# A change to a kernel

A Trainium2 kernel in raw Bass for eight cores. Each change is traced through the code before it is run; then its result is given, and at the end why.

## The inputs

From the reference program:

~~~python
D_MODEL = 1024
BATCH = 1
SEQ = 1024
DEPTH = 1
D_MIX = D_MODEL
ATTN_HEADS = 8
HEAD_DIM = 64
D_ATTN = ATTN_HEADS * HEAD_DIM
D_CONV = D_MIX - D_ATTN
CONV_GROUPS = 8
CONV_K = 31
DILATED_PATTERNS = ((128, 1), (512, 4), (2048, 16))
BLK = 128
D_FF = 2816
D_IN = 3 * D_ATTN + 2 * D_CONV
EPS = 1e-6
kernel_name = "hybrid_dilated_attn_conformer_conv_macaron"
_drawn_inputs = setup_inputs
def setup_inputs(seed: int = 0) -> dict:
    key = jax.random.key(seed)
    ks = jax.random.split(key, 20)
    L = DEPTH
    def nrm(k, shape, scale):
        return jax.random.normal(k, shape, jnp.float32) * scale
    def gain(k, shape):
        return 1.0 + 0.02 * jax.random.normal(k, shape, jnp.float32)
    return {
        "x": jax.random.normal(ks[0], (BATCH, SEQ, D_MODEL), jnp.float32),
        "ffn1_norm": gain(ks[1], (L, D_MODEL)),
        "ffn1_w_gate": nrm(ks[2], (L, D_MODEL, D_FF), D_MODEL ** -0.5),
        "ffn1_w_up": nrm(ks[3], (L, D_MODEL, D_FF), D_MODEL ** -0.5),
        "ffn1_w_down": nrm(ks[4], (L, D_FF, D_MODEL), D_FF ** -0.5),
        "mix_norm": gain(ks[5], (L, D_MODEL)),
        "w_in": nrm(ks[6], (L, D_MODEL, D_IN), D_MODEL ** -0.5),
        "q_norm": gain(ks[7], (L, HEAD_DIM)),
        "k_norm": gain(ks[8], (L, HEAD_DIM)),
        "conv_w": nrm(ks[9], (L, CONV_K, D_CONV), CONV_K ** -0.5),
        "conv_b": nrm(ks[10], (L, D_CONV), 0.02),
        "conv_ln_g": gain(ks[11], (L, D_CONV)),
        "conv_ln_b": nrm(ks[12], (L, D_CONV), 0.02),
        "w_out": nrm(ks[13], (L, D_MIX, D_MODEL), D_MIX ** -0.5),
        "ffn2_norm": gain(ks[14], (L, D_MODEL)),
        "ffn2_w_gate": nrm(ks[15], (L, D_MODEL, D_FF), D_MODEL ** -0.5),
        "ffn2_w_up": nrm(ks[16], (L, D_MODEL, D_FF), D_MODEL ** -0.5),
        "ffn2_w_down": nrm(ks[17], (L, D_FF, D_MODEL), D_FF ** -0.5),
    }
def setup_inputs(seed=0):
    import zlib
    import numpy as np
    out = dict(_drawn_inputs(seed))
    spreads = {}
    factors = {'ffn1_norm': 6.081,
     'mix_norm': 5.854,
     'q_norm': 8.0,
     'k_norm': 8.0,
     'conv_b': 29.312,
     'conv_ln_g': 47.432,
     'conv_ln_b': 56.912,
     'ffn2_norm': 7.826}
    for name, (base, spread) in spreads.items():
        noise = np.random.default_rng([zlib.crc32(name.encode()), seed]).standard_normal(out[name].shape)
        drawn = base * np.exp(spread * noise) if base else spread * noise
        out[name] = __import__('jax').numpy.asarray(drawn.astype(out[name].dtype))
    for name, factor in factors.items():
        out[name] = (out[name] * factor).astype(out[name].dtype)
    return out
~~~

## The kernel

This version passes the check below. Parts that the changes do not touch are left out, as marked.

~~~python
import concourse.bass as bass
from concourse import mybir
from contextlib import ExitStack
F32 = mybir.dt.float32
F32R = mybir.dt.float32r
ALU = mybir.AluOpType
ACT = mybir.ActivationFunctionType
AX = mybir.AxisListType
SBUF = 16512
P = 128
CORES = 8
D = 1024
SEQ = 1024
DT = D // P
FF = 2816
FT = FF // P
CHUNKS = FT // 2
HEADS, DH = 8, 64
# ... lines 19 to 39 left out
UNIT = 1024
FRONT, BACK = slice(0, UNIT // 2), slice(UNIT // 2, UNIT)
# ... lines 42 to 51 left out
    return U_FFN2 + (j if c == 0 else 6 * c - 2 + j)
def split_before(c):
    return min(max(6 * c + 5, 10), 6 * CHUNKS)
def next_units(c):
    return range(U_FFN2 + split_before(c), U_FFN2 + split_before(c + 1))
def down_unit(c, f):
# ... lines 58 to 70 stand in the diff
def pair_slot(k):
    return 2 * (k % 2)
# ... lines 73 to 79 stand in the diff
    return len(PRODUCTS) * (k - PLAIN) + PRODUCTS.index(name) + 1
def product_bank(k, name):
    return (product_count(k, name) - 1) % 4
def read_count(k, name):
    return len(READS) * (k - PLAIN) + READS.index(name) + 1
def down_order():
    order = []
    for c in range(CHUNKS):
        if c in (0, CHUNKS - 1):
            order += [(c, d, t) for t in range(2) for d in range(DT)]
        else:
            order += [(c, 4 * h + i, t) for h in range(2) for t in range(2) for i in range(4)]
# ... lines 92 to 112 stand in the diff
    return {block: n + 1 for n, block in enumerate(order)}
HI, LO = block_hi_order(), block_lo_order()
LANE_GATE, LANE_UP, LANE_HALF = 0, 2, 4
RAW_BASE = [16 * CHUNKS] * 2 + [16 + 32 * (CHUNKS - 1)] * 2 + [32 * len(range(i, FT, 3)) for i in range(3)] + [0] * 5
def half_done(j):
# ... lines 118 to 127 stand in the diff
H_UNIT = [3, 4, 0, 1, 2]
R_H, R_TMP = RAW, RAW + len(H_UNIT)
R_PLACE, IN_PLACE = R_TMP + 1, 2
RAW_SLOTS, SPLIT_SLOTS = R_PLACE + IN_PLACE, SPLIT + KH_FREED + XH_FREED
SPLIT_ORDER = [0, 3, 1, 2, 4, 5, 7, 6]
FREED_ORDER = ([SPLIT] + [SPLIT_ORDER[(U_WO - U_CONV + i) % SPLIT] for i in range(6)]
# ... lines 134 to 137 left out
def slot_tables():
    raw, split = [], []
    for n in range(UNITS):
# ... lines 141 to 144 left out
        elif m < 0:
# ... lines 146 to 173 left out
def build(nc, xT, stream, smalls, cols_in, ident_in, table_in, out):
    ctx = ExitStack()
    with ctx:
# ... lines 177 to 186 left out
        bh = at(101376, "bh", [P, BLOCKS, BLOCK], F32R)
        bl = at(138240, "bl", [P, BLOCKS, BLOCK], F32R)
        br = at(138240, "br", [P, BLOCKS, BLOCK])
# ... lines 190 to 225 left out
        def two(buf, slot):
            return buf[:, slot:slot + 2, :].rearrange("p a n -> p (a n)")
# ... lines 228 to 235 left out
        def raw_buf(n):
            r = RAW_OF[n]
            if r >= R_PLACE:
                return two(br, 2 * SPLIT_OF[n])
# ... lines 240 to 288 left out
        block_hi = sem("block_hi")
        block_lo = sem("block_lo")
        sums = sem("sums")
        t_raw = sem("t_raw")
        t1_diff = sem("t1_diff")
        products = sem("products")
# ... lines 295 to 298 left out
        act_lo = sem("act_lo")
        raw_in = [sem(f"raw_in{r}") for r in range(RAW_SLOTS)]
# ... lines 301 to 303 left out
        norms = {ph: {k: sem(f"{ph}_{k}") for k in
                      ("sq", "acc", "stat", "root", "inv", "kept", "spread", "scale", "along", "hi", "lo0", "lo1")}
                 for ph in ("ffn1", "proj")}
        g_done = [sem(f"g_done{t}") for t in range(2)]
        u_done = [sem(f"u_done{t}") for t in range(2)]
        g_read = [sem(f"g_read{t}") for t in range(2)]
        g_silu = [sem(f"g_silu{t}") for t in range(2)]
        g_scaled = [sem(f"g_scaled{t}") for t in range(2)]
        u_read = [sem(f"u_read{t}") for t in range(2)]
# ... lines 313 to 352 left out
        def wait_raw(eng, n):
            eng.wait_ge(raw_in[RAW_OF[n]], RAW_BASE[RAW_OF[n]] + 16 * sum(RAW_OF[m] == RAW_OF[n] for m in range(U_CONV, n + 1)))
        def wait_used(eng, n):
            if n < U_Q:
                eng.wait_ge(ca_done if n % 2 != U_CONV % 2 else cg_done, (n - U_CONV) // 2 + 1)
            elif n < U_K:
                eng.wait_ge(qs["done"], 1)
            elif n < U_V:
                eng.wait_ge(ks["done"], 2 * (n - U_K) + 2)
            elif n < U_WO:
                eng.wait_ge(v_done, KT)
            elif n < U_FFN2:
# ... lines 365 to 376 left out
        def add_squares(eng, ph, t, tiles=range(1, DT)):
            m, total, square = norms[ph], acc[ph][:, t, :], squares[ph]
# ... lines 379 to 389 left out
        def wait_gate_in(eng, k):
            eng.wait_ge(raw_in[LANE_GATE + k % 2], 16 * (k // 2 + 1))
        def wait_up_in(eng, k):
            eng.wait_ge(raw_in[LANE_UP + k % 2], 16 + 32 * (k // 2))
        @block.sync
        def _(sp):
            def load_unit(n):
                before = last_before(RAW_OF, n)
                if before is not None:
                    wait_lo(sp, before)
                elif RAW_OF[n] == R_TMP:
                    sp.wait_ge(ks["stat"], PAIRS)
                    sp.wait_ge(qs["lo"], 1)
                elif n >= U_FFN2:
                    sp.wait_ge(t_done, probs_before(RAW_OF[n]))
                elif n < U_CONV + IN_PLACE:
                    wait_product(sp, FT - 2, ("P2", "P7")[n - U_CONV])
                else:
                    wait_product(sp, FT - 1, "P4")
                sp.dma_start(raw_buf(n), stream[n, :, :]).then_inc(raw_in[RAW_OF[n]], 16)
            def load_a21(k):
                if k >= PLAIN + 2:
# ... lines 412 to 418 stand in the diff
                    wait_product(sp, k - 2, "P4")
                sp.dma_start(br[:, a22_slot(k), :], stream[gate_unit(k) + 1, :, BACK]).then_inc(raw_in[LANE_UP + k % 2], 16)
            def load_pair(k):
# ... lines 422 to 432 stand in the diff
            for n in range(2):
                sp.dma_start(br[:, UNIT_SLOT[n], :], stream[n, :, FRONT]).then_inc(front_in[n], 16)
            for t in range(2):
                for d in range(0, DT, 2):
                    if t == 0 and d == DT // 2:
                        for n in range(2):
                            sp.dma_start(br[:, UNIT_SLOT[n] + 1, :], stream[n, :, BACK]).then_inc(raw_in[(LANE_GATE, LANE_UP)[n]], 16)
                    sp.dma_start(h[:, d:d + 2, th(t)], xT[:, d:d + 2, th(t)]).then_inc(x_in[t][d // 2], 16)
                if t == 0:
                    sp.dma_start(cols[:, :], cols_in).then_inc(c_in, 16)
# ... lines 443 to 448 stand in the diff
                load_a21(k)
# ... lines 450 to 455 stand in the diff
                load_a22(k)
                load_half(k - 2)
            load_half(FT - 2)
            load_half(FT - 1)
            for n in range(U_CONV, UNITS):
                load_unit(n)
            for c in range(2):
                sp.wait_ge(out_ready, c + 1)
                sp.dma_start(out[:, c * 512:(c + 1) * 512], hq[:, c * 512:(c + 1) * 512]).then_inc(stored, 16)
            sp.wait_ge(stored, 32)
        @block.gpsimd
        def _(pool):
            def lo_part(n):
                pool.wait_ge(w_hi, n - U_CONV + 1)
                pool.tensor_tensor(split_buf(n, False), raw_buf(n), split_buf(n, True).bitcast(F32),
                                   ALU.subtract).then_inc(w_lo["pool"], 1)
            for k in range(PLAIN):
                for t in range(2):
                    pool.wait_ge(norms["ffn1"]["along"], t + 1)
                    pool.wait_ge(g_silu[t], k + 1)
                    pool.tensor_tensor(tmp[:, t, :], tmp[:, t, :], along[:, t, :], ALU.mult).then_inc(g_scaled[t], 1)
            pool.wait_ge(norms["proj"]["acc"], 14)
            lo_part(U_CONV + 6)
            lo_part(U_CONV + 7)
            for p in range(PAIRS):
                pool.wait_ge(norms["proj"]["along"], 1)
# ... lines 482 to 493 left out
        def _(act):
            def hi_part(n):
# ... lines 496 to 499 left out
                elif SPLIT_OF[n] > SPLIT:
                    act.wait_ge(o_done, PAIRS)
                elif n >= U_FFN2:
                    act.wait_ge(s_done, HEADS)
                elif n < U_CONV + IN_PLACE:
                    wait_product(act, FT - 2, ("P2", "P7")[n - U_CONV])
                elif n < U_CONV + 6:
                    wait_product(act, FT - 1, "P4")
                else:
                    act.wait_ge(down_done, half_done(FT - 3) if n == U_CONV + 6 else 16 * CHUNKS)
                nc.scalar.activation(split_buf(n, True), raw_buf(n), ACT.Copy).then_inc(w_hi, 1)
            def norm_hi(ph, t, d):
                m = norms[ph]
# ... lines 513 to 518 left out
                nc.scalar.activation(out_hi, h[:, d, th(t)], ACT.Copy, scale=consts[:, g:g + 1]).then_inc(m["hi"], 1)
            def square(ph, t, d):
                m = norms[ph]
# ... lines 522 to 526 left out
            def norm_root(ph, t):
                m, c = norms[ph], norm_columns(ph, t)
                act.wait_ge(m["stat"], t + 1)
                nc.scalar.activation(sm[:, c], ps[:, STAT_BANK[ph], c], ACT.Sqrt, bias=eps_col[:, 0:1]).then_inc(m["root"], 1)
            def norm_spread(ph, t):
                m = norms[ph]
                act.wait_ge(m["kept" if ph == "ffn1" else "inv"], t + 1)
                nc.scalar.activation((spread1 if ph == "ffn1" else spread)[:, t * 384:t * 384 + 384].rearrange("p (b c) -> p b c", c=P),
                                     sm[:, 3 * t:3 * t + 3].unsqueeze(2).to_broadcast([P, 3, P]), ACT.Copy).then_inc(m["spread"], 1)
            def norm_along(ph, t):
                m = norms[ph]
                act.wait_ge(m["scale"], t + 1)
                if ph == "proj":
                    act.wait_ge(g_scaled[t], 2 * FT - PLAIN)
                nc.scalar.activation(along[:, t, :], ps[:, SCALE_BANK[ph][t], 0:HALF], ACT.Copy).then_inc(m["along"], 1)
            act.wait_ge(const_ready, 1)
            nc.scalar.activation(eps_col[:, 1:2], eps_col[:, 0:1], ACT.Sqrt)
            for n in range(2):
                act.wait_ge(front_in[n], 16)
                nc.scalar.activation(bh[:, UNIT_SLOT[n], :], br[:, UNIT_SLOT[n], :], ACT.Copy).then_inc(block_hi, 1)
            act.wait_ge(g_in, 16)
            for d in range(DT):
                if d == 4:
                    for n in range(2):
                        act.wait_ge(raw_in[(LANE_GATE, LANE_UP)[n]], 16)
                        nc.scalar.activation(bh[:, UNIT_SLOT[n] + 1, :], br[:, UNIT_SLOT[n] + 1, :], ACT.Copy).then_inc(block_hi, 1)
# ... lines 553 to 556 left out
            for n in (2, 3):
                act.wait_ge(raw_in[(LANE_GATE, LANE_UP)[n % 2] + 1], 16)
                nc.scalar.activation(two(bh, UNIT_SLOT[n]), two(br, UNIT_SLOT[n]), ACT.Copy).then_inc(block_hi, 1)
            def silu_plain(k, t):
                act.wait_ge(g_read[t], k + 1)
                nc.scalar.activation(tmp[:, t, :], tmp[:, t, :], ACT.Silu).then_inc(g_silu[t], 1)
            def gate_hi_plain(k, t):
                act.wait_ge(u_read[t], k + 1)
                nc.scalar.activation(gated_hi(k, t), tmp[:, 2 + t, :], ACT.Copy).then_inc(act_hi, 1)
            def pair_hi(k):
                wait_gate_in(act, k)
                nc.scalar.activation(two(bh, pair_slot(k)), two(br, pair_slot(k)), ACT.Copy).then_inc(block_hi, 1)
            def a22_hi(k):
                wait_up_in(act, k)
                nc.scalar.activation(bh[:, a22_slot(k), :], br[:, a22_slot(k), :], ACT.Copy).then_inc(block_hi, 1)
            def sums_hi(k, group):
                first = {"s12": "S2", "s34": "S3"}[group]
                act.wait_ge(sums, 4 * (k - PLAIN) + {"s12": 2, "s34": 4}[group])
                nc.scalar.activation(two(bh, sum_slot(k, first)), two(br, sum_slot(k, first)), ACT.Copy).then_inc(block_hi, 1)
            def half_hi(j):
                act.wait_ge(raw_in[LANE_HALF + j % 3], 32 * (j // 3 + 1))
                nc.scalar.activation(two(bh, half_slot(j)), two(br, half_slot(j)), ACT.Copy).then_inc(block_hi, 1)
            def turned_hi_x(i, done):
                if i == X_T3:
                    act.wait_ge(norms["ffn1"]["acc"], 14)
                if i == X_T4:
                    act.wait_ge(norms["ffn1"]["stat"], 2)
# ... lines 584 to 589 stand in the diff
            norm_spread("ffn1", 0)
            square("ffn1", 1, 2)
            square("ffn1", 1, 3)
            norm_along("ffn1", 0)
            silu_plain(0, 0)
            for d in range(4, DT):
                square("ffn1", 1, d)
# ... lines 597 to 616 stand in the diff
            for k in range(PLAIN, FT):
                n = k - PLAIN + 1
                wait_product(act, k, "P1")
                if k == PLAIN:
                    act.wait_ge(act_lo, 2 * PLAIN)
                else:
                    act.wait_ge(gate_done, n - 1)
                nc.scalar.activation(tmp[:, 0, :], ps[:, product_bank(k, "P1"), 0:HALF], ACT.Copy).then_inc(p1_read, 1)
# ... lines 625 to 632 stand in the diff
                else:
                    half_hi(k)
                    hi_part(U_CONV)
                    hi_part(U_CONV + 1)
                for t in (1, 0):
                    act.wait_ge(g_scaled[t], 2 * k - PLAIN + 1)
# ... lines 639 to 642 left out
                nc.scalar.activation(kh[:, k % 4, :], kraw[:, k % 4, :], ACT.Copy).then_inc(act_hi, 1)
# ... lines 644 to 657 left out
            for p in range(PAIRS):
# ... lines 659 to 670 left out
                if p == 1:
                    norm_along("proj", 1)
                    act.wait_ge(hq_turned, 1)
                    act.wait_ge(norms["proj"]["acc"], 14)
                    nc.scalar.activation(hq[:, :], flat(ps, 4, D), ACT.Copy).then_inc(hq_ready, 1)
# ... lines 676 to 688 left out
            def k_spread(j):
# ... lines 690 to 694 left out
                nc.scalar.activation(spread[:, :].rearrange("p (b c) -> p b c", c=DH),
                                     sm[:, k_columns(j)].unsqueeze(2).to_broadcast([P, 2 * KT, DH]), ACT.Copy).then_inc(ks["spread"], 1)
            def k_hi(j):
                act.wait_ge(ks["norm"], j + 1)
                nc.scalar.activation(kh[:, j, :], h[:, j, :], ACT.Copy).then_inc(ks["hi"], 1)
            def v_out(n):
# ... lines 701 to 703 left out
                nc.scalar.activation(value_out(i, True), ps[rows, V_BANKS[n], :].rearrange("p (a n) -> p a n", n=P),
                                     ACT.Copy, scale=sm[rows, S_ROWS + i:S_ROWS + i + 1]).then_inc(v_hi, 1)
            def exponent(n):
                act.wait_ge(s_masked, n + 1)
                nc.scalar.activation(probs(n), probs(n), ACT.Exp, bias=sm[:, S_MAX + n:S_MAX + n + 1], scale=-1.0,
                                     accum_out=sm[:, S_SUM + n:S_SUM + n + 1]).then_inc(s_exp, 1)
            act.wait_ge(qs["done"], 1)
            act.wait_ge(norms["proj"]["inv"], 2)
            nc.scalar.activation(flat(tmp, 2, ATT), ps[:, 4, :], ACT.Square, scale=sm[:, S_ROWS + KT:S_ROWS + KT + 1]).then_inc(qs["sq"], 1)
# ... lines 713 to 715 left out
            nc.scalar.activation(sm[:, S_Q:S_Q + HEADS], sm[:, S_Q:S_Q + HEADS], ACT.Sqrt, bias=eps_col[:, 0:1],
                                 scale=1.0 / DH).then_inc(qs["root"], 1)
# ... lines 718 to 720 left out
            nc.scalar.activation(qh[:, :, :].rearrange("p a n -> p (a n)"), flat(tmp, 2, ATT), ACT.Copy).then_inc(qs["hi"], 1)
# ... lines 722 to 772 left out
            def gain_hi(d):
# ... lines 774 to 777 left out
                nc.scalar.activation(mh[:, d, :], gain_in(d), ACT.Copy, scale=consts[:, g:g + 1]).then_inc(n3["hi"], 1)
# ... lines 779 to 787 left out
            nc.scalar.activation(sm[:, S_N3 + 3:S_N3 + 4], sm[:, S_N3 + 2:S_N3 + 3], ACT.Sqrt, bias=eps_col[:, 0:1],
                                 scale=1.0 / D).then_inc(n3["root"], 1)
            def turned_hi(c):
# ... lines 791 to 793 left out
                nc.scalar.activation(qh[:, 2 * (c % 2):2 * (c % 2) + 2, :].rearrange("p a n -> p (a n)"),
                                     ps[:, 2 + c % 2, 0:256], ACT.Copy).then_inc(f2["hi"], 1)
            for c in range(CHUNKS):
# ... lines 797 to 807 left out
                nc.scalar.activation(ysq[:, 2 * (c % 2):2 * (c % 2) + 2, :].rearrange("p a n -> p (a n)"),
                                     ps[:, c % 2, 0:256], ACT.Silu, scale=sm[:, S_N3 + 4:S_N3 + 5]).then_inc(f2["silu"], 1)
            turned_hi(CHUNKS - 1)
        @block.vector
        def _(dve):
            def lo_part(n):
# ... lines 814 to 816 left out
                nc.vector.tensor_tensor(split_buf(n, False), raw_buf(n), split_buf(n, True).bitcast(F32),
                                        ALU.subtract).then_inc(w_lo["dve"], 1)
            def inverse(ph, t):
                m = norms[ph]
# ... lines 821 to 827 left out
            def norm_lo(ph, t, d):
                m, g = norms[ph], C_G[ph] + d
# ... lines 830 to 832 left out
                nc.vector.scalar_tensor_tensor(out=out_lo, in0=h[:, d, th(t)], scalar=consts[:, g:g + 1],
                                               in1=out_hi.bitcast(F32), op0=ALU.mult, op1=ALU.subtract).then_inc(m[f"lo{t}"], 1)
            nc.vector.memset(eps_col[:, 0:1], EPS).then_inc(const_ready, 1)
            nc.vector.memset(ones[:, :], 1.0 / ATT).then_inc(const_ready, 1)
            for n in range(2):
                s = UNIT_SLOT[n]
                dve.wait_ge(block_hi, HI["front", n])
                nc.vector.tensor_tensor(bl[:, s, :], br[:, s, :], bh[:, s, :].bitcast(F32), ALU.subtract).then_inc(block_lo, 1)
            dve.wait_ge(g_in, 16)
            for d in range(DT):
                if d == 4:
                    for n in range(2):
                        s = UNIT_SLOT[n] + 1
                        dve.wait_ge(block_hi, HI["back", n])
                        nc.vector.tensor_tensor(bl[:, s, :], br[:, s, :], bh[:, s, :].bitcast(F32), ALU.subtract).then_inc(block_lo, 1)
# ... lines 848 to 852 left out
            for n in (2, 3):
                s = UNIT_SLOT[n]
                dve.wait_ge(block_hi, HI["unit", n])
                nc.vector.tensor_tensor(two(bl, s), two(br, s), two(bh, s).bitcast(F32), ALU.subtract).then_inc(block_lo, 1)
            inverse("ffn1", 0)
            nc.vector.tensor_scalar(negqg[:, :], consts[:, C_QG:C_QG + 1], -(DH ** -0.5), None, ALU.mult)
            def scaled_gate(k, t):
                dve.wait_ge(norms["ffn1"]["along"], t + 1)
                dve.wait_ge(g_done[t], k + 1)
                if k:
                    dve.wait_ge(u_read[t], k)
                nc.vector.tensor_tensor(tmp[:, t, :], ps[:, 2 * t, 0:HALF], along[:, t, :], ALU.mult).then_inc(g_read[t], 1)
            def gate_product(k, t):
                dve.wait_ge(g_scaled[t], k + 1)
                dve.wait_ge(u_done[t], k + 1)
                if k:
                    dve.wait_ge(act_lo, 2 * (k - 1) + t + 1)
                nc.vector.tensor_tensor(tmp[:, 2 + t, :], tmp[:, t, :], ps[:, 2 * t + 1, 0:HALF], ALU.mult).then_inc(u_read[t], 1)
            def gated_rest(k, t):
                dve.wait_ge(act_hi, 2 * k + t + 1)
                nc.vector.tensor_tensor(gated_lo(k, t), tmp[:, 2 + t, :], gated_hi(k, t).bitcast(F32), ALU.subtract).then_inc(act_lo, 1)
# ... lines 874 to 878 left out
            def key_difference():
                nc.vector.tensor_tensor(xraw[:, X_T1, :, :], h[:, 0:4, th(1)], h[:, 0:4, th(0)], ALU.subtract).then_inc(t1_diff, 1)
            def key_gain():
                dve.wait_ge(t1_diff, 1)
                for d in range(4):
                    g = C_G["ffn1"] + d
                    nc.vector.tensor_scalar(xraw[:, X_T1, d, :], xraw[:, X_T1, d, :], consts[:, g:g + 1], None, ALU.mult).then_inc(t_raw, 1)
            def key_sum(i, minus, first, t):
                for d in range(4):
                    g = C_G["ffn1"] + first + d
                    dve.wait_ge(t_raw, (0 if i == X_T2 else 4) + d + 1)
                    nc.vector.scalar_tensor_tensor(out=xraw[:, i, d, :], in0=h[:, first + d, th(t)], scalar=consts[:, g:g + 1],
# ... lines 891 to 903 stand in the diff
                wait_gate_in(dve, k)
                dve.wait_ge(sums, 4 * (k - PLAIN) + 1)
                nc.vector.tensor_tensor(s2, s1, a11, ALU.subtract).then_inc(sums, 1)
# ... lines 907 to 914 stand in the diff
                dve.wait_ge(sums, 4 * (k - PLAIN) + 2)
                nc.vector.tensor_tensor(s4, a12, s2, ALU.subtract).then_inc(sums, 1)
            def pair_lo(k):
                s = pair_slot(k)
                dve.wait_ge(block_hi, HI["pair", k])
                dve.wait_ge(sums, 4 * (k - PLAIN) + 4)
                nc.vector.tensor_tensor(two(bl, s), two(br, s), two(bh, s).bitcast(F32), ALU.subtract).then_inc(block_lo, 1)
            def a22_lo(k):
                s = a22_slot(k)
                dve.wait_ge(block_hi, HI["a22", k])
                dve.wait_ge(sums, 4 * (k - PLAIN) + 4)
                nc.vector.tensor_tensor(bl[:, s, :], br[:, s, :], bh[:, s, :].bitcast(F32), ALU.subtract).then_inc(block_lo, 1)
            def sums_lo(k, group):
                s = sum_slot(k, {"s12": "S2", "s34": "S3"}[group])
                dve.wait_ge(block_hi, HI[group, k])
                dve.wait_ge(sums, 4 * (k - PLAIN) + 4)
                nc.vector.tensor_tensor(two(bl, s), two(br, s), two(bh, s).bitcast(F32), ALU.subtract).then_inc(block_lo, 1)
            def half_lo(j):
                s = half_slot(j)
                dve.wait_ge(block_hi, HI["half", j])
                nc.vector.tensor_tensor(two(bl, s), two(br, s), two(bh, s).bitcast(F32), ALU.subtract).then_inc(block_lo, 1)
# ... lines 936 to 941 stand in the diff
            gate_product(0, 0)
            scaled_gate(1, 0)
# ... lines 944 to 977 stand in the diff
                bank = {name: ps[:, product_bank(k, name), 0:HALF] for name in PRODUCTS}
                wait_product(dve, k, "P6")
                dve.wait_ge(p1_read, n)
                if k > PLAIN:
                    dve.wait_ge(gate_done, n - 1)
                nc.vector.tensor_tensor(near_up, near_gate, bank["P6"], ALU.add).then_inc(product_read, 1)
                for q in parts[0]:
                    add_down(q)
                if k > PLAIN:
# ... lines 987 to 994 stand in the diff
                if new:
                    s3_s4(k + 1)
# ... lines 997 to 1005 stand in the diff
                for q in parts[1]:
                    add_down(q)
                wait_read(dve, k, "G1")
                nc.vector.tensor_tensor(far_gate, far_gate, along[:, 1, :], ALU.mult).then_inc(g_scaled[1], 1)
                if new:
                    sums_lo(k + 1, "s12")
                else:
                    half_lo(k)
# ... lines 1014 to 1017 left out
                if new:
                    sums_lo(k + 1, "s34")
# ... lines 1020 to 1030 left out
                if new:
                    a22_lo(k + 1)
# ... lines 1033 to 1039 left out
                wait_read(dve, k, "U0")
                if k >= 4:
                    dve.wait_ge(down_done, 16 * (k // 2 - 1))
                else:
                    dve.wait_ge(u_done[1], PLAIN)
                nc.vector.tensor_tensor(kraw[:, k % 4, :], flat(tmp, 0, KEYS), flat(tmp, 2, KEYS), ALU.mult).then_inc(gate_done, 1)
# ... lines 1046 to 1053 stand in the diff
                    act_rest(k)
                    for q in parts[3][2:]:
                        add_down(q)
            for q in range(16):
                add_down(16 * (CHUNKS - 1) + q)
                if 3 <= q < 3 + DT:
# ... lines 1060 to 1069 left out
            def conv_gate(p):
                dve.wait_ge(norms["proj"]["along"], 1)
# ... lines 1072 to 1088 left out
            def k_copy(j):
                dve.wait_ge(norms["proj"]["along"], 2)
# ... lines 1091 to 1094 left out
            def linear_unit(p):
                dve.wait_ge(sig_scaled, p + 1)
                dve.wait_ge(ca_done, p + 1)
                if p == 1:
                    dve.wait_ge(norms["proj"]["scale"], 2)
# ... lines 1100 to 1140 left out
            def k_lo(j):
                dve.wait_ge(ks["hi"], j + 1)
                nc.vector.tensor_tensor(kl[:, j, :], h[:, j, :], kh[:, j, :].bitcast(F32), ALU.subtract).then_inc(ks["lo"], 1)
            def v_rest(n):
# ... lines 1145 to 1147 left out
                nc.vector.scalar_tensor_tensor(out=value_out(i, False), in0=ps[rows, V_BANKS[n], :].rearrange("p (a n) -> p a n", n=P),
                                               scalar=sm[rows, S_ROWS + i:S_ROWS + i + 1], in1=value_out(i, True).bitcast(F32),
                                               op0=ALU.mult, op1=ALU.subtract).then_inc(v_lo, 1)
# ... lines 1151 to 1210 left out
            def head_lo(n):
# ... lines 1212 to 1214 left out
                nc.vector.tensor_tensor(ml[rows, p, :], ps[rows, 6 + p % 2, e * P:(e + 1) * P], mh[rows, p, :].bitcast(F32),
                                        ALU.subtract).then_inc(o_lo, 1)
# ... lines 1217 to 1223 left out
            for d in range(DT):
                dve.wait_ge(n3["hi"], d + 1)
                g = C_G["ffn2"] + d
                nc.vector.scalar_tensor_tensor(out=ml[:, d, :], in0=gain_in(d), scalar=consts[:, g:g + 1], in1=mh[:, d, :].bitcast(F32),
                                               op0=ALU.mult, op1=ALU.subtract).then_inc(n3["lo"], 1)
# ... lines 1229 to 1234 left out
            def turned_lo(c):
                s = slice(2 * (c % 2), 2 * (c % 2) + 2)
                dve.wait_ge(f2["hi"], c + 1)
                nc.vector.tensor_tensor(ql[:, s, :].rearrange("p a n -> p (a n)"), ps[:, 2 + c % 2, 0:256],
                                        qh[:, s, :].rearrange("p a n -> p (a n)").bitcast(F32), ALU.subtract).then_inc(f2["lo"], 1)
# ... lines 1240 to 1260 left out
        def _(pe):
# ... lines 1262 to 1265 left out
            def norm_stats(ph, t):
                m, bank = norms[ph], STAT_BANK[ph]
                pe.wait_ge(m["acc"], 7 * (t + 1))
                for b, o in enumerate(BOFF):
                    mm = nc.tensor.matmul(ps[:, bank, 3 * t + b:3 * t + b + 1], acc[ph][:, t, o:o + P], cols[:, 0:1], start=True, stop=True)
                if ph == "proj" and t == 1:
                    for b, o in enumerate(KOFF):
# ... lines 1273 to 1275 left out
            def norm_scales(ph, t):
                m = norms[ph]
                pe.wait_ge(m["spread"], t + 1)
                for b, o in enumerate(BOFF):
                    mm = nc.tensor.transpose(ps[:, SCALE_BANK[ph][t], o:o + P], (spread1 if ph == "ffn1" else spread)[:, t * 384 + b * P:t * 384 + (b + 1) * P], ident[:, :])
                mm.then_inc(m["scale"], 1)
# ... lines 1282 to 1290 left out
            def plain(n, t, d):
                s = slice(d % 4 * P, (d % 4 + 1) * P)
                slot = UNIT_SLOT[n] + d // 4
                return three(ps[:, 2 * t + n % 2, 0:HALF], bh[:, slot, s], bl[:, slot, s], x_plain(d, t, True), x_plain(d, t, False),
                             d == 0, d == DT - 1)
            pe.wait_ge(block_lo, LO["front", 1])
            for t in range(2):
                for d in range(DT):
                    if t == 0 and d == DT // 2:
                        pe.wait_ge(block_lo, LO["back", 1])
                    pe.wait_ge(norms["ffn1"][f"lo{t}"], d + 1)
                    for g in range(2):
                        mm = plain(g, t, d)
                        if d == DT - 1:
                            mm.then_inc((g_done if g == 0 else u_done)[t], 1)
# ... lines 1306 to 1310 left out
            for t in range(2):
                pe.wait_ge(g_read[t], 1)
                pe.wait_ge(block_lo, LO["unit", 2])
                for d in range(DT):
                    mm = plain(2, t, d)
                mm.then_inc(g_done[t], 1)
                if t == 0:
                    norm_stats("ffn1", 1)
                pe.wait_ge(u_read[t], 1)
                pe.wait_ge(block_lo, LO["unit", 3])
                for d in range(DT):
                    if t == 0 and d == DT // 2:
# ... lines 1323 to 1334 stand in the diff
                    pe.wait_ge(down_added, q - 3)
                for f in range(2):
                    slot = half_slot(j) + f
                    mm = three(ps[:, 4 + q % 4, 0:HALF], bh[:, slot, s], bl[:, slot, s], gated_hi(2 * c + f, t), gated_lo(2 * c + f, t),
                               f == 0, f == 1)
                mm.then_inc(down_done, 1)
            def product(k, name, slot, x):
                before = product_count(k, name) - 4
                if before <= 0:
                    pe.wait_ge((g_read[0], u_read[0], g_read[1], u_read[1])[before + 3], PLAIN)
# ... lines 1345 to 1350 left out
                if k == PLAIN and x >= X_T1:
                    pe.wait_ge(block_lo, LO["key", x])
                for d in range(4):
                    s = slice(d * P, (d + 1) * P)
                    mm = three(ps[:, product_bank(k, name), 0:HALF], bh[:, slot, s], bl[:, slot, s], xoh[:, x, d, :], xol[:, x, d, :],
# ... lines 1356 to 1359 left out
            for k in range(PLAIN, FT):
                parts = down_parts(k)
                pe.wait_ge(block_lo, LO["pair", k])
                product(k, "P1", pair_slot(k), X_B11)
                pe.wait_ge(block_lo, LO["s12", k])
                product(k, "P6", sum_slot(k, "S2"), X_T2)
                for q in parts[0]:
                    down(q)
                product(k, "P5", sum_slot(k, "S1"), X_T1)
                pe.wait_ge(block_lo, LO["s34", k])
                product(k, "P3", sum_slot(k, "S4"), X_B22)
# ... lines 1371 to 1373 left out
                product(k, "P7", sum_slot(k, "S3"), X_T3)
                for q in parts[2]:
                    down(q)
                pe.wait_ge(block_lo, LO["a22", k])
                product(k, "P4", a22_slot(k), X_T4)
# ... lines 1379 to 1383 left out
            for p in range(PAIRS):
# ... lines 1385 to 1388 left out
                if p == 0:
                    for d in range(DT):
                        pe.wait_ge(norms["proj"]["lo0"], d + 1)
# ... lines 1392 to 1402 left out
                else:
# ... lines 1404 to 1407 left out
                    if p == 2:
                        pe.wait_ge(norms["proj"]["along"], 1)
# ... lines 1410 to 1423 left out
            def k_tile(j):
# ... lines 1425 to 1430 left out
                pe.wait_ge(norms["proj"]["lo1"], 8)
# ... lines 1432 to 1438 left out
            def k_stats(j):
                pe.wait_ge(ks["sq"], j + 1)
                for b, o in enumerate(KOFF):
# ... lines 1442 to 1618 left out
def kernel(**inputs):
# ... lines 1620 to 1645 left out
    stream = np.ascontiguousarray(np.stack(units))
# ... lines 1647 to 1658 left out
    for core in range(CORES):
# ... lines 1660 to 1685 left out
    for core in range(CORES):
        res[0, queries[core]] = r.results[core]["out"]
    return res
~~~

## The check

Each version is built for the chip and then run in the instruction-level simulator with its race detector on. The run must end, and the outputs must be finite and agree with the reference within bounds. A version can fail by a data race, a semaphore race, a deadlock, NaN or inf, wrong values, a read of memory that it has not written, or a refusal by the build. The simulator fills memory that was never written with NaN and refuses most reads of bytes that still belong to an earlier tile. The race detector takes semaphore waits and drains, with what follows from them, as order. Queue order serves between TensorE's matmuls and transposes, except in the row-tile case below; on another engine it does not order a compute instruction's write after an earlier compute instruction's read, whatever the distance. It also counts as data races, when nothing orders them, two engines on one PSUM bank and 32-partition quadrant, reads included; two matmuls from different row tiles of one tiling mode into one bank and quadrant; and two Pool instructions in which different Q7 cores both read or both write the same 16 partitions, the cores being counted from each operand's start partition. A wait on an engine's compute instruction covers its earlier compute instructions. Most reads of SBUF or PSUM bytes last written under another tensor's name are refused, padding included.

## Change 1, to the kernel above

~~~diff
--- before.py
+++ after.py
@@ -58,13 +58,13 @@
     return U_FFN2 + (6 * c + 8 + f if c < CHUNKS - 1 else 6 * CHUNKS - 2 + f)
 RAW, SPLIT = 4, 8
 KH_FREED, XH_FREED = 2, 5
-PLAIN = 2
+PLAIN = 3
 PRODUCTS = ("P1", "P6", "P5", "P3", "P2", "P7", "P4")
 READS = ("V", "V2", "G1", "G0", "W", "U1", "U0")
 LAST_READ = {"P6": "V", "P2": "G0", "P5": "V2", "P7": "U1", "P3": "G1", "P4": "U0"}
 BLOCK = UNIT // 2
 BLOCKS = 18
-UNIT_SLOT = (0, 2, 6, 8)
+UNIT_SLOT = (0, 2, 6, 8, 0, 16)
 X_B11, X_B21, X_B22, X_T1, X_T2, X_T3, X_T4 = range(7)
 def gate_unit(k):
     return 6 * (k // 2) + 2 * (k % 2)
@@ -73,7 +73,7 @@
 def a22_slot(k):
     return 4 + k % 2
 def sum_slot(k, i):
-    return 6 + (4 * (k - PLAIN) + 4 + ("S2", "S1", "S3", "S4").index(i)) % 6
+    return 6 + (4 * (k - PLAIN) + 2 + ("S2", "S1", "S3", "S4").index(i)) % 6
 def half_slot(j):
     return 12 + 2 * (j % 3)
 def product_count(k, name):
@@ -92,21 +92,21 @@
     return order
 DOWN_ORDER = down_order()
 def block_hi_order():
-    order = [("front", 0), ("front", 1), ("back", 0), ("back", 1), ("unit", 2), ("unit", 3), ("half", 0), ("half", 1), ("key", X_T2),
-             ("key", X_T1), ("pair", PLAIN), ("s12", PLAIN), ("s34", PLAIN), ("key", X_T3), ("key", X_T4), ("a22", PLAIN)]
+    order = [("front", 0), ("front", 1), ("back", 0), ("back", 1), ("unit", 2), ("unit", 3), ("unit", 4), ("unit", 5), ("key", X_T2),
+             ("half", 0), ("key", X_T1), ("half", 1), ("pair", PLAIN), ("s12", PLAIN), ("s34", PLAIN), ("key", X_T3), ("key", X_T4),
+             ("a22", PLAIN)]
     for k in range(PLAIN, FT):
         new = k + 1 < FT
         order += [("pair", k + 1), ("a22", k + 1)] if new else []
-        order += [("half", k - 1)] if k > PLAIN else []
+        order += [("half", k - 1)]
         order += [("s12", k + 1), ("s34", k + 1)] if new else [("half", k)]
     return {block: n + 1 for n, block in enumerate(order)}
 def block_lo_order():
-    order = [("front", 0), ("front", 1), ("back", 0), ("back", 1), ("unit", 2), ("unit", 3), ("half", 0), ("half", 1), ("key", X_T2),
-             ("pair", PLAIN), ("s12", PLAIN), ("key", X_T1), ("s34", PLAIN)]
+    order = [("front", 0), ("front", 1), ("back", 0), ("back", 1), ("unit", 2), ("unit", 3), ("unit", 4), ("unit", 5), ("half", 0),
+             ("half", 1), ("key", X_T2), ("pair", PLAIN), ("s12", PLAIN), ("key", X_T1), ("s34", PLAIN), ("key", X_T3), ("key", X_T4),
+             ("a22", PLAIN)]
     for k in range(PLAIN, FT):
-        if k == PLAIN:
-            order += [("key", X_T3), ("pair", k + 1), ("key", X_T4), ("a22", k), ("s12", k + 1), ("s34", k + 1), ("a22", k + 1)]
-        elif k + 1 < FT:
+        if k + 1 < FT:
             order += [("pair", k + 1), ("s12", k + 1), ("s34", k + 1), ("a22", k + 1), ("half", k - 1)]
         else:
             order += [("half", k - 1), ("half", k)]
@@ -118,10 +118,10 @@
     c, h = divmod(j, 2)
     return 16 * (c + 1) if c in (0, CHUNKS - 1) else 16 * c + 8 * h + 8
 def down_parts(k):
-    if k < PLAIN + 2:
+    if k < 4:
         return [range(0)] * 4
     first, parts = 16 * (k // 2 - 1) + 8 * (k % 2), []
-    for n in (0, 0, 4, 4) if k == PLAIN + 2 else (0, 1, 2, 5) if k == FT - 1 else (3, 3, 2, 0) if k % 2 else (0, 2, 3, 3):
+    for n in (0, 0, 4, 4) if k == 4 else (0, 1, 2, 5) if k == FT - 1 else (3, 3, 2, 0) if k % 2 else (0, 2, 3, 3):
         parts.append(range(first, first + n))
         first += n
     return parts
@@ -412,7 +412,7 @@
                     sp.wait_ge(sums, 4 * (k - 2 - PLAIN) + 3)
                     sp.wait_ge(block_hi, HI["a22", k - 2])
                 else:
-                    sp.wait_ge(block_hi, HI["unit", 3] if k % 2 else HI["back", 1])
+                    sp.wait_ge(block_hi, HI["unit", 3 if k % 2 else 5])
                 sp.dma_start(a21[:, k % 2, :], stream[gate_unit(k) + 1, :, FRONT]).then_inc(raw_in[LANE_UP + k % 2], 16)
             def load_a22(k):
                 if k >= PLAIN + 2:
@@ -422,11 +422,13 @@
                 if k >= PLAIN + 2:
                     wait_product(sp, k - 2, "P2")
                 else:
-                    sp.wait_ge((g_done, u_done)[k % 2][1], 1)
+                    sp.wait_ge((g_done, u_done)[k % 2][1], PLAIN if k > PLAIN else 1)
                 sp.dma_start(two(br, pair_slot(k)), stream[gate_unit(k), :, :]).then_inc(raw_in[LANE_GATE + k % 2], 16)
             def load_half(j):
                 if j >= 3:
                     sp.wait_ge(down_done, half_done(j - 3))
+                elif j == 2:
+                    sp.wait_ge(u_done[1], PLAIN)
                 for f in range(2):
                     sp.dma_start(br[:, half_slot(j) + f, :], stream[6 * (j // 2) + 4 + f, :, BACK if j % 2 else FRONT]).then_inc(raw_in[LANE_HALF + j % 3], 16)
             sp.dma_start(consts[:, :], smalls).then_inc(g_in, 16)
@@ -443,6 +445,11 @@
                     sp.dma_start(ident[:, :], ident_in).then_inc(c_in, 16)
             for n in (2, 3):
                 sp.dma_start(two(br, UNIT_SLOT[n]), stream[n, :, :]).then_inc(raw_in[(LANE_GATE, LANE_UP)[n % 2] + 1], 16)
+            sp.wait_ge(block_hi, HI["back", 1])
+            for i, part in enumerate((FRONT, BACK)):
+                sp.dma_start(br[:, UNIT_SLOT[5] + i, :], stream[gate_unit(2) + 1, :, part]).then_inc(raw_in[LANE_UP], 16)
+            sp.wait_ge(g_done[1], 1)
+            sp.dma_start(two(br, UNIT_SLOT[4]), stream[gate_unit(2), :, :]).then_inc(raw_in[LANE_GATE], 16)
             load_half(0)
             load_half(1)
             for k in (PLAIN, PLAIN + 1):
@@ -450,6 +457,7 @@
                 load_a22(k)
             load_pair(PLAIN)
             load_pair(PLAIN + 1)
+            load_half(2)
             for k in range(PLAIN + 2, FT):
                 load_a21(k)
                 load_pair(k)
@@ -584,6 +592,14 @@
                 act.wait_ge(*done)
                 nc.scalar.activation(xoh[:, i, :, :].rearrange("p a n -> p (a n)"), xraw[:, i, :, :].rearrange("p a n -> p (a n)"),
                                      ACT.Copy).then_inc(block_hi, 1)
+            def unit_hi(n):
+                if n == 4:
+                    act.wait_ge(g_done[1], 1)
+                    wait_gate_in(act, 2)
+                else:
+                    act.wait_ge(norms["ffn1"]["scale"], 2)
+                    wait_up_in(act, 2)
+                nc.scalar.activation(two(bh, UNIT_SLOT[n]), two(br, UNIT_SLOT[n]), ACT.Copy).then_inc(block_hi, 1)
             norm_root("ffn1", 0)
             square("ffn1", 1, 0)
             square("ffn1", 1, 1)
@@ -597,20 +613,27 @@
             norm_root("ffn1", 1)
             gate_hi_plain(0, 0)
             norm_spread("ffn1", 1)
-            half_hi(0)
+            unit_hi(4)
             norm_along("ffn1", 1)
             silu_plain(0, 1)
             silu_plain(1, 0)
-            half_hi(1)
-            turned_hi_x(X_T2, (t_raw, 8))
+            unit_hi(5)
             gate_hi_plain(0, 1)
             gate_hi_plain(1, 0)
             silu_plain(1, 1)
+            turned_hi_x(X_T2, (t_raw, 8))
+            half_hi(0)
+            gate_hi_plain(1, 1)
+            silu_plain(2, 0)
             turned_hi_x(X_T1, (t_raw, 4))
-            gate_hi_plain(1, 1)
+            half_hi(1)
             pair_hi(PLAIN)
+            silu_plain(2, 1)
             sums_hi(PLAIN, "s12")
             sums_hi(PLAIN, "s34")
+            act.wait_ge(u_done[1], PLAIN)
+            gate_hi_plain(2, 0)
+            gate_hi_plain(2, 1)
             turned_hi_x(X_T3, (t_raw, 12))
             turned_hi_x(X_T4, (t_raw, 16))
             a22_hi(PLAIN)
@@ -625,8 +648,7 @@
                 if k + 1 < FT:
                     pair_hi(k + 1)
                     a22_hi(k + 1)
-                if k > PLAIN:
-                    half_hi(k - 1)
+                half_hi(k - 1)
                 if k + 1 < FT:
                     sums_hi(k + 1, "s12")
                     sums_hi(k + 1, "s34")
@@ -891,13 +913,14 @@
                                                    in1=xraw[:, minus, d, :], op0=ALU.mult, op1=ALU.subtract).then_inc(t_raw, 1)
             def key_lo(i):
                 dve.wait_ge(block_hi, HI["key", i])
+                dve.wait_ge(t_raw, 16)
                 nc.vector.tensor_tensor(xol[:, i, :, :].rearrange("p a n -> p (a n)"), xraw[:, i, :, :].rearrange("p a n -> p (a n)"),
                                         xoh[:, i, :, :].rearrange("p a n -> p (a n)").bitcast(F32), ALU.subtract).then_inc(block_lo, 1)
             def s1_s2(k):
                 if k > PLAIN + 1:
                     wait_product(dve, k - 2, "P7")
-                elif k > PLAIN:
-                    dve.wait_ge(u_done[1], PLAIN)
+                else:
+                    dve.wait_ge(u_done[1], 2)
                 wait_up_in(dve, k)
                 s1, s2, a11 = br[:, sum_slot(k, "S1"), :], br[:, sum_slot(k, "S2"), :], br[:, pair_slot(k), :]
                 nc.vector.tensor_tensor(s1, a21[:, k % 2, :], br[:, a22_slot(k), :], ALU.add).then_inc(sums, 1)
@@ -907,8 +930,6 @@
             def s3_s4(k):
                 if k > PLAIN:
                     wait_product(dve, k - 1, "P5")
-                else:
-                    dve.wait_ge(g_done[1], PLAIN)
                 s2, s3, s4 = br[:, sum_slot(k, "S2"), :], br[:, sum_slot(k, "S3"), :], br[:, sum_slot(k, "S4"), :]
                 a11, a12 = br[:, pair_slot(k), :], br[:, pair_slot(k) + 1, :]
                 nc.vector.tensor_tensor(s3, a21[:, k % 2, :], a11, ALU.subtract).then_inc(sums, 1)
@@ -936,6 +957,10 @@
             def act_rest(k):
                 dve.wait_ge(act_hi, PLAIN + k + 1)
                 nc.vector.tensor_tensor(kl[:, k % 4, :], kraw[:, k % 4, :], kh[:, k % 4, :].bitcast(F32), ALU.subtract).then_inc(act_lo, 1)
+            def unit_lo(n):
+                slot = UNIT_SLOT[n]
+                dve.wait_ge(block_hi, HI["unit", n])
+                nc.vector.tensor_tensor(two(bl, slot), two(br, slot), two(bh, slot).bitcast(F32), ALU.subtract).then_inc(block_lo, 1)
             key_difference()
             scaled_gate(0, 0)
             add_squares(dve, "ffn1", 1)
@@ -944,34 +969,44 @@
             inverse("ffn1", 1)
             gated_rest(0, 0)
             key_gain()
-            half_lo(0)
             scaled_gate(0, 1)
+            unit_lo(4)
             key_sum(X_T2, X_T1, 4, 1)
             gate_product(0, 1)
             gate_product(1, 0)
-            half_lo(1)
+            unit_lo(5)
             gated_rest(0, 1)
             scaled_gate(1, 1)
             gated_rest(1, 0)
             key_sum(X_T3, X_T2, 0, 0)
+            gate_product(1, 1)
+            scaled_gate(2, 0)
+            half_lo(0)
+            gated_rest(1, 1)
             key_sum(X_T4, X_T2, 4, 0)
-            gate_product(1, 1)
-            gated_rest(1, 1)
+            gate_product(2, 0)
+            half_lo(1)
+            key_lo(X_T2)
+            s1_s2(PLAIN)
+            scaled_gate(2, 1)
+            s3_s4(PLAIN)
+            pair_lo(PLAIN)
+            sums_lo(PLAIN, "s12")
+            gate_product(2, 1)
+            gated_rest(2, 0)
+            gated_rest(2, 1)
             for q in range(16):
                 add_down(q)
                 if q == 1:
-                    key_lo(X_T2)
-                if q == 3:
-                    s1_s2(PLAIN)
-                if q == 5:
-                    s3_s4(PLAIN)
+                    key_lo(X_T1)
+                if q == 4:
+                    sums_lo(PLAIN, "s34")
                 if q == 7:
-                    pair_lo(PLAIN)
-                if q == 9:
-                    sums_lo(PLAIN, "s12")
-                if q == 11:
-                    key_lo(X_T1)
-            sums_lo(PLAIN, "s34")
+                    key_lo(X_T3)
+                if q == 10:
+                    key_lo(X_T4)
+                if q == 12:
+                    a22_lo(PLAIN)
             for k in range(PLAIN, FT):
                 n, new, parts = k - PLAIN + 1, k + 1 < FT, down_parts(k)
                 near_gate, far_gate, near_up, far_up = (tmp[:, i, :] for i in range(4))
@@ -987,8 +1022,6 @@
                     act_rest(k - 1)
                 if new:
                     s1_s2(k + 1)
-                if k == PLAIN:
-                    key_lo(X_T3)
                 wait_product(dve, k, "P5")
                 wait_read(dve, k, "V")
                 nc.vector.tensor_tensor(far_up, near_up, bank["P5"], ALU.add).then_inc(product_read, 1)
@@ -997,9 +1030,6 @@
                     pair_lo(k + 1)
                 else:
                     half_lo(k - 1)
-                if k == PLAIN:
-                    key_lo(X_T4)
-                    a22_lo(PLAIN)
                 wait_product(dve, k, "P3")
                 wait_read(dve, k, "V2")
                 nc.vector.tensor_tensor(far_gate, far_up, bank["P3"], ALU.add).then_inc(product_read, 1)
@@ -1046,8 +1076,7 @@
                 if new:
                     for q in parts[3]:
                         add_down(q)
-                    if k > PLAIN:
-                        half_lo(k - 1)
+                    half_lo(k - 1)
                 else:
                     for q in parts[3][:2]:
                         add_down(q)
@@ -1323,12 +1352,23 @@
                         norm_scales("ffn1", 1)
                     mm = plain(3, t, d)
                 mm.then_inc(u_done[t], 1)
+            for t in range(2):
+                pe.wait_ge(g_read[t], 2)
+                pe.wait_ge(block_lo, LO["unit", 4])
+                for d in range(DT):
+                    mm = plain(4, t, d)
+                mm.then_inc(g_done[t], 1)
+                pe.wait_ge(u_read[t], 2)
+                pe.wait_ge(block_lo, LO["unit", 5])
+                for d in range(DT):
+                    mm = plain(5, t, d)
+                mm.then_inc(u_done[t], 1)
             def down(q):
                 c, d, t = DOWN_ORDER[q]
                 j, s = 2 * c + d // 4, slice(d % 4 * P, (d % 4 + 1) * P)
                 pe.wait_ge(block_lo, LO["half", j])
                 if c == 0:
-                    pe.wait_ge(act_lo, 2 * (PLAIN - 1) + t + 1)
+                    pe.wait_ge(act_lo, 3 + t)
                 else:
                     pe.wait_ge(act_lo, PLAIN + 2 * c + 2)
                 if q >= 4:
~~~

### Trace

1. Hunks in order:
- `PLAIN` becomes 3. `UNIT_SLOT` gains units 4 (blocks 0,1) and 5 (blocks 16,17). The `sum_slot` offset becomes 2.
- The hi and lo order tables change, and `down_parts` gets literal 4s.
- SP: waits of `load_a21` and `load_pair`, a wait for half 2, loads of units 4 and 5, an explicit `load_half(2)`.
- ACT: `unit_hi`, a reordered prologue, an unconditional `half_hi(k - 1)`.
- DVE: `key_lo` waits t_raw 16, changed `s1_s2`/`s3_s4` waits, `unit_lo`, a reordered prologue.
- PE: matmuls of units 4 and 5 into banks 2t + n%2, and `act_lo` 3+t in `down`.

2. Which blocks overlap? `br` and `bl` both start at 138240, so the lo part overwrites the raw one in place. The pair for k=3 takes blocks 2,3 (old unit 1) and the pair for k=4 takes 0,1 (old unit 4). a22 takes 5, then 4. For k=3, S2,S1,S3,S4 = 8,9,10,11; for k=4, 6,7,8,9; for k=5, 10,11,6,7. Half 2 takes 16,17 (old unit 5).

3. Reuse, one at a time:
- Unit 4's load waits `g_done[1]` 1. PE completes in order, so unit 0 is fully read.
- Pair 3 waits `u_done[1]` 1, which covers unit 1. Pair 4 waits `g_done[1]` 3, which covers unit 4.
- Half 2 waits `u_done[1]` 3, which covers unit 5.
- S1,S2 of k=3 overwrite unit 3 after `u_done[1]` 2. S3,S4 use 10,11, which no unit held, so the removed `g_done` wait has nothing to guard. S1,S2 of k=4 overwrite unit 2, covered by the same 2.
- S3,S4 of k=4 wait for P5 of k=3; P6 and P5 read blocks 8 and 9. S1,S2 of k=5 wait for P7, after P3.

The ACT writes into `bh` follow these same events.

4. DMA counts. LANE_GATE: unit 0 back 16, unit 4 32, pair 4 48; `wait_gate_in` asks 32 for k=2 and 48 for k=4. LANE_GATE+1: unit 2 16, pair 3 32, asked 32. LANE_UP: 16, then two DMAs of unit 5 make 48, asked 16+32; k=4 asks 80. LANE_UP+1: unit 3 16, then a21 and a22 make 48, asked 48. Could an early DMA meet an older wait? Unit 5 is loaded after `HI["back", 1]`. `load_a21(3)` waits for unit 3's hi and stands ahead of pair 3 on SP; `load_a21(4)` waits for unit 5's hi. No wait can be filled by a later DMA. `RAW_BASE` totals are unchanged: 11 gate loads per lane and 16+320 for up.

5. Tables against code. ACT issues unit 4, unit 5, T2, half 0, T1, half 1, pair, s12, s34, T3, T4, a22: the hi table. DVE issues unit 4, unit 5, half 0, half 1, T2, pair, s12, then T1 (q=1), s34 (q=4), T3, T4, a22 inside the adds: the lo table. The loop gives pair, s12, s34, a22, half k-1 from k=3, and half 20 and half 21 at k=21. Both agree.

6. Does the prologue deadlock? ACT's `unit_hi(4)` wants `g_done[1]` 1, which needs x parts made earlier, and a load that SP issues on that same event. `unit_hi(5)` wants `scale` 2, produced inside PE's unit 3, t=0, which wants `u_read[0]` 1 and the spread that ACT issued earlier. DVE's `scaled_gate(0,1)` wants `along` 2, ahead of `unit_hi(5)`. `gate_product(1,0)` wants silu(1,0), also ahead. `unit_lo(5)` follows. `scaled_gate(2,0)` wants unit 4, t=0: `g_read[0]` 2 and LO unit 4, both available. `half_lo(0)` wants T2 hi (t_raw 8, already issued) and half 0. `gate_product(2,0)` wants silu(2,0), ahead of T1 hi. `s1_s2(3)` wants a21, a22 and pair 3, which SP issues before blocking on `g_done[1]` 3. `scaled_gate(2,1)` wants PE to finish unit 5, t=0; its LO is ready.

7. The end of the prologue: ACT's silu(2,1) follows `pair_hi(3)`, s12 wants sums 2 and s34 wants sums 4, all issued by DVE before `gate_product(2,1)`. That product completes on silu(2,1) and `u_done[1]` 3. ACT's wait for `u_done[1]` 3 depends on `u_read[1]` 2 and LO unit 5 only. `gated_rest(2,0)` then has its act_hi 5. No cycle appears.

8. tmp and the counts. `gate_product(2,t)` waits act_lo 3+t; the rests are (0,0),(0,1),(1,0),(1,1), so 3 and 4 free the right buffers. The chunk 0 `down` waits the same 3+t, both f values covered. Chunk 1 waits PLAIN+4 = 7: six plain rests plus `act_rest(3)`. For k=4 `down_parts` is 0,0,4,4, after that rest. ACT's first product copy waits act_lo 6. `g_scaled` 2k-3+1 = 4 at k=3, Pool's three plus one.

9. PSUM: unit 4 uses banks 0 and 2 behind `g_read[t]` 2, unit 5 banks 1 and 3 behind `u_read[t]` 2. The first four products wait the four reads at 3, in bank order 0,1,2,3. Each group's opening flag clears only its own bank, and each bank has one open group.

10. `key_sum(X_T4)` now comes after the rest that gives act_lo 4, so the act_lo wait in `down` alone would not order h's reads before `add_down`. As queue order does not serve on DVE, is it a race? `key_lo(X_T2)` waits t_raw 16 before any add, covering every key sum. That also protects raw T2, read by T3 and T4.

11. `gated_hi(2,t)` may share bytes with the x quarter not among the `X_B` names; the maps are left out. The write waits `u_done[1]` 3, and the lo write follows through act_hi 5, so every plain matmul has finished reading.

12. Blocks 16,17 are used earlier than before. `bh` is written after `scale` 2, past the spread's transposes. Whether another tensor lies under `br` 16,17 (171008 to 175104) during the first squares is in left-out lines.

13. The tail: S2 of k=21 is (74)%6 = 2, block 8, as (80)%6 was, and k=20 also agrees, so the in-place U_CONV loads still match. Product banks shift: 133 products instead of 140, P4 last in bank 0. Could the projection strike an unread bank? Its first matmuls wait for `lo0`, which DVE issues after all product reads, and ACT's P1 read was waited by DVE. Closed.

14. Forecast: no fault found on the printed lines. The riskiest new access is DVE adding into h after the key sums' reads, closed by `dve.wait_ge(t_raw, 16)`. The main remainder is the unseen address map below blocks 16,17. The version should pass.

Verdict before the run: it passes the check (chance of passing: 84 in 100).

### Result

The version passed the check. It also gave the right result on a Trainium2 chip.

## Why change 1 passed

A near version failed with a data race:

~~~text
RaceCondition: Single-core race (core 0)
READ(bl_56) without proper synchronization with prior op WRITE(br_57) that updates raw_in11 to 16, but this READ only waited on raw_in11 >= 0. The prior op is SDMA packets on HWDGE queue of SP (qSPDynamicHW) engines 0,1,2,3,4,5,6,7,8,9,10,11,12,13,14,15 (#122 on engine 0).
Prior Instruction I-309 :  SP DMACopy wait:S[products]>=125 out=[dt.float32@br_57_set+3072:[[9216, 128], [1, 1024]]] in=[dt.float32@in_stream_set+8781824:[[1024, 128], [1, 1024]]] queue=qSPDynamicHW mode=Copy oob_is_err=True cce_op=AluOpType.bypass single_packet=False ant_dge_precooked=True  update:S[raw_in11]+=16
[cut]
~~~

From that version to this one:

~~~diff
--- before.py
+++ after.py
@@ -74,5 +74,5 @@
     return 4 + k % 2
 def sum_slot(k, i):
-    return 6 + (4 * (k - PLAIN) + 4 + ("S2", "S1", "S3", "S4").index(i)) % 6
+    return 6 + (4 * (k - PLAIN) + 2 + ("S2", "S1", "S3", "S4").index(i)) % 6
 def half_slot(j):
     return 12 + 2 * (j % 3)
@@ -920,5 +920,5 @@
                 if k > PLAIN + 1:
                     wait_product(dve, k - 2, "P7")
-                elif k > PLAIN:
+                else:
                     dve.wait_ge(u_done[1], 2)
                 wait_up_in(dve, k)
@@ -931,6 +931,4 @@
                 if k > PLAIN:
                     wait_product(dve, k - 1, "P5")
-                else:
-                    dve.wait_ge(g_done[1], 2)
                 s2, s3, s4 = br[:, sum_slot(k, "S2"), :], br[:, sum_slot(k, "S3"), :], br[:, sum_slot(k, "S4"), :]
                 a11, a12 = br[:, pair_slot(k), :], br[:, pair_slot(k) + 1, :]
~~~

The place most easily broken is the end of the product loop. `bl` and `br` both start at 138240, so a raw load destroys a lo part in place. The load of unit `U_CONV + 1` waits only for `wait_product(sp, FT - 2, "P7")`, which is 7·17 + 6 = 125, while the k=21 products still lie ahead.

The near version's message shows that load: `products` >= 125, writing `br` from element 3072, 3072/512 = block 6, two blocks long. There `sum_slot` kept `+ 4` with `PLAIN` at 3. For k=21 it gave S2, S1, S3, S4 = blocks 10, 11, 6, 7. The DMA therefore struck S3 and S4 of k=21 while P3 and P7 had still to read them. The READ of `bl` is likely one of those matmuls; the printed message does not name the instruction.

With `+ 2`, k=21 uses 8, 9, 10, 11. Blocks 6 and 7 belong to S3 and S4 of k=20, whose last readers are P3 and then P7 of k=20, exactly what count 125 covers. The kernel before the change had the same layout: 80 % 6 and 74 % 6 are both 2.

The deciding rule comes from the message: nothing orders the load with the read. The Trainium skill, on its page "DMA: Bandwidth & Descriptors", likewise says that DMA engines do not wait on semaphores themselves: any wait happens on the issuing sequencer before dispatch, so the load is held back only by what SP waited for before it, its own wait being `products` at 125.

The trace in hindsight. The forecast was right. Step 13 decided it: it recomputed 74 % 6 = 2, block 8, equal to the old 80 % 6, and checked k=20 as well. It did not name the P7 wait (count 125) or blocks 6 and 7, and step 14 ranked another access as riskiest. Steps 11 and 12 rested on left-out address lines; the race-free, correct run settles for the simulator that no conflict arises at `gated_hi(2, t)` or blocks 16 and 17. Step 10 took the target of `add_down` from left-out lines.

To carry over. When a loop's start index changes and its buffer slots rotate by that index, recompute the slots of the last two trips and compare them with the blocks that later loads overwrite, together with the product each load waits for.
